# A change to a kernel

A Trainium2 kernel in Tile. Each change is traced through the code before it is run; then its result is given, and at the end why.

## The inputs

From the reference program:

~~~python
D_MODEL = 1024
BATCH = 1
SEQ = 2048
DEPTH = 2
GRID_W = 64
CHUNK = 128
Q_BLOCK = 128
D_A = D_MODEL // 2
H_A = 8
HD_A = D_A // H_A
D_B = D_MODEL // 2
HEAD_DIM = 64
H_B = D_B // HEAD_DIM
KV_HEADS = 2
Q_PER_KV = H_B // KV_HEADS
D_KV = KV_HEADS * HEAD_DIM
ROPE_AXIS_DIM = HEAD_DIM // 2
ROPE_THETA = 10000.0
EPS = 1e-6
SPLITS = (D_A, D_A, D_A, D_B, D_KV, D_KV, D_B)
D_IN = sum(SPLITS)
D_MIX = D_A + D_B
kernel_name = "hybrid_gmlp_axial_gqa_encoder"
_drawn_inputs = setup_inputs
def setup_inputs(seed: int = 0) -> dict:
    key = jax.random.key(seed)
    ks = jax.random.split(key, 12)
    f32 = jnp.float32
    x = jax.random.normal(ks[0], (BATCH, SEQ, D_MODEL), f32)
    w_in = jax.random.normal(ks[1], (DEPTH, D_MODEL, D_IN), f32) * D_MODEL ** -0.5
    w_out = jax.random.normal(ks[2], (DEPTH, D_MIX, D_MODEL), f32) * D_MIX ** -0.5
    pre_g = 1.0 + 0.05 * jax.random.normal(ks[3], (DEPTH, D_MODEL), f32)
    post_g = 1.0 + 0.05 * jax.random.normal(ks[4], (DEPTH, D_MODEL), f32)
    ln_a_g = 1.0 + 0.05 * jax.random.normal(ks[5], (DEPTH, D_A), f32)
    ln_a_b = 0.02 * jax.random.normal(ks[6], (DEPTH, D_A), f32)
    spatial_w = jax.random.normal(ks[7], (DEPTH, H_A, CHUNK, CHUNK), f32) * CHUNK ** -0.5
    spatial_b = 1.0 + 0.05 * jax.random.normal(ks[8], (DEPTH, H_A, CHUNK), f32)
    q_norm_g = 1.0 + 0.05 * jax.random.normal(ks[9], (DEPTH, HEAD_DIM), f32)
    k_norm_g = 1.0 + 0.05 * jax.random.normal(ks[10], (DEPTH, HEAD_DIM), f32)
    return {"x": x, "w_in": w_in, "w_out": w_out, "pre_g": pre_g, "post_g": post_g,
            "ln_a_g": ln_a_g, "ln_a_b": ln_a_b, "spatial_w": spatial_w, "spatial_b": spatial_b,
            "q_norm_g": q_norm_g, "k_norm_g": k_norm_g}
def setup_inputs(seed=0):
    import zlib
    import numpy as np
    out = dict(_drawn_inputs(seed))
    spreads = {}
    factors = {'ln_a_b': 3.579, 'q_norm_g': 8.0, 'k_norm_g': 8.0}
    for name, (base, spread) in spreads.items():
        noise = np.random.default_rng([zlib.crc32(name.encode()), seed]).standard_normal(out[name].shape)
        drawn = base * np.exp(spread * noise) if base else spread * noise
        out[name] = __import__('jax').numpy.asarray(drawn.astype(out[name].dtype))
    for name, factor in factors.items():
        out[name] = (out[name] * factor).astype(out[name].dtype)
    return out
~~~

## The kernel

This version passes the check below. Parts that the changes do not touch are left out, as marked.

~~~python
from contextlib import ExitStack
import concourse.bass as bass
import concourse.tile as tile
from concourse import bass_utils, mybir
from concourse.bass import ds, ts
from concourse.masks import make_identity
from concourse._compat import with_exitstack
F32 = mybir.dt.float32
F32R = mybir.dt.float32r
F16 = mybir.dt.float16
I32 = mybir.dt.int32
AF = mybir.ActivationFunctionType
# ... lines 13 to 15 left out
DRAM = bass.MemoryType.DRAM
P = 128
D = 1024
ND = D // P
GRP = 512
TPG = GRP // P
NH = 8
HD = 64
NKV = 2
EPS = 1e-6
WB = 256
C_U, C_VA, C_GA, C_Q, C_K, C_GB = 0, 512, 1024, 1536, 2048, 2304
RSQRT_MAGIC = float(0x5F3759DF)
# ... lines 29 to 31 left out
NORM_SCALE = -8192.0 / D ** 0.5
@with_exitstack
def encoder(ctx: ExitStack, tc, x, w_in, w_out, pre_g, post_g, ln_a_g, ln_a_b,
            spatial_w, spatial_b, q_norm_g, k_norm_g, rope, out):
    nc = tc.nc
    S = x.shape[1]
# ... lines 38 to 43 stand in the diff
    wp = ctx.enter_context(tc.tile_pool(name="wp", bufs=5))
    fp = ctx.enter_context(tc.tile_pool(name="fp", bufs=12))
    rowp = ctx.enter_context(tc.tile_pool(name="rowp", bufs=5))
    lay = ctx.enter_context(tc.tile_pool(name="lay", bufs=1))
    small = ctx.enter_context(tc.tile_pool(name="small", bufs=2))
    psum = ctx.enter_context(tc.tile_pool(name="psum", bufs=1, space=PSUM))
    dram = ctx.enter_context(tc.tile_pool(name="dram", bufs=1, space=DRAM))
# ... lines 51 to 53 left out
        return wp.tile(shape, dt, name=name, tag="w")
    def f_t(name, n=GRP, dt=F32):
        return fp.tile([P, n], dt, name=name, tag="f")
    def row_t(name, shape=(P, D), dt=F32):
        return rowp.tile(list(shape), dt, name=name, tag="row")
    def ps_t(name):
        return psum.tile([P, GRP], F32, name=name, tag="ps", bufs=8)
# ... lines 61 to 65 left out
            def f(*args, **kw):
                return tc.keep_in_program_order(call(*args, **kw))
            return f
    PE, ACT, DVE, POOL = Pinned(nc.tensor), Pinned(nc.scalar), Pinned(nc.vector), Pinned(nc.gpsimd)
    ident = const.tile([P, P], F32, name="ident")
    make_identity(nc, ident)
    ones1 = const.tile([1, P], F32, name="ones1")
    nc.vector.memset(ones1, 1.0)
    two = const.tile([P, 32], F32, name="two")
    nc.vector.memset(two, 2.0)
    ws_d = dram.tile([P, 2, NH * P], F32, name="ws_d")
    xn_d = [[dram.tile([P, D], F32, name=f"xn_{l}_{t}") for t in range(NT)] for l in range(DEPTH - 1)]
    q_d = [dram.tile([NH, 2, HD, GRP], F32, name=f"q_d{g}") for g in range(NG)]
# ... lines 79 to 84 stand in the diff
        return x[0, t * P:(t + 1) * P, :] if l == 0 else xn_d[l - 1][t]
    def x_dst(l, t):
        return out[0, t * P:(t + 1) * P, :] if l == DEPTH - 1 else xn_d[l][t]
    def rsqrt_steps(ms, n, tag, v):
        y = small.tile([P, n], F32, name="rs_y", tag=f"rs_y{tag}")
        t = small.tile([P, n], F32, name="rs_t", tag=f"rs_t{tag}")
        steps = [lambda: v.tensor_scalar(y.bitcast(I32), ms.bitcast(I32), -0.5, RSQRT_MAGIC, ALU.mult, ALU.add)]
        for _ in range(3):
            steps += [lambda: v.tensor_tensor(t, y, y, ALU.mult),
                      lambda: v.scalar_tensor_tensor(t, t, -0.5, ms, ALU.mult, ALU.mult),
                      lambda: v.scalar_tensor_tensor(y, t, 1.5, y, ALU.add, ALU.mult)]
        return y, steps
    def rsqrt_row_steps(ss, z, tag, v):
        m = small.tile([P, 1], F32, name="rs_m", tag=f"rs_m{tag}")
        t = small.tile([P, 1], F32, name="rs_t", tag=f"rs_t{tag}")
        steps = [lambda: v.tensor_scalar(m, ss[:, 0:1], ss[:, 1:2], D * EPS, ALU.add, ALU.add),
                 lambda: v.tensor_scalar(z.bitcast(I32), m.bitcast(I32), -0.5, RSQRT_MAGIC, ALU.mult, ALU.add)]
        for c in (-3.0, -12.0, -768.0):
            steps += [lambda: v.scalar_tensor_tensor(t, z, z, m, ALU.mult, ALU.mult),
                      lambda c=c: v.scalar_tensor_tensor(z, t, c, z, ALU.add, ALU.mult)]
        return steps
    def rsqrt(ms, n, tag):
        y, steps = rsqrt_steps(ms, n, tag, nc.vector)
        for f in steps:
# ... lines 109 to 112 left out
    class Background:
        def __init__(self):
            self.now = 0
            self.jobs = []
        def add(self, delay, f):
            self.jobs.append((self.now + delay, f))
            self.jobs.sort(key=lambda j: j[0])
        def tick(self):
            self.now += 1
            for _ in range(2):
                if self.jobs and self.jobs[0][0] <= self.now:
                    self.jobs.pop(0)[1]()
        def flush(self):
            while self.jobs:
                self.jobs.pop(0)[1]()
    bg = Background()
    PASSES = ((0, 0), (0, 1), (1, 0))
# ... lines 130 to 135 stand in the diff
            nc.sync.dma_start(self.g_pre, pre_g[self.l].rearrange("(t p) -> p t", p=P))
            self.w_kv = self.split_w(raw)
        def gains(self):
            l = self.l
            self.two = lay.tile([P, 32], F32, name="two_v")
            self.gain_q = lay.tile([P, 2, HD], F32, name="gain_q")
            self.gain_k = lay.tile([P, 2, HD], F32, name="gain_k")
            for gain, src in ((self.gain_k, k_norm_g), (self.gain_q, q_norm_g)):
                nc.sync.dma_start(gain[:, 0, :], src[l].partition_broadcast(P))
                gv = gain[:, 1, :].rearrange("p (a h i) -> p a h i", a=2, h=2)
                sv = src[l].rearrange("(a h i) -> a h i", a=2, h=2)
                for h in range(2):
                    nc.sync.dma_start(gv[:, :, h, :], sv[:, 1 - h, :].partition_broadcast(P))
            nc.vector.tensor_scalar_mul(self.gain_q, self.gain_q, HD ** -0.5)
        def spatial_weights(self):
            l = self.l
            self.lng = lay.tile([P, 4], F32, name="lng")
            nc.sync.dma_start(self.lng, ln_a_g[l].rearrange("(t p) -> p t", p=P))
            self.zbias = lay.tile([P, 4, P], F32, name="zbias")
            wsT = row_t("wsT")
            for hf in range(2):
                raw = f_t("fa")
                nc.sync.dma_start(raw.rearrange("p (g j) -> p g j", g=4),
                                  spatial_w[l, 4 * hf:4 * hf + 4].rearrange("g i j -> i g j"))
                hi = f_t("fh", dt=F32R)
                lo = f_t("fl", dt=F32R)
                def t(hf=hf, raw=raw, hi=hi, lo=lo):
                    ps = ps_t("pt")
                    for g in range(4):
                        PE.transpose(ps[:, g * P:(g + 1) * P], raw[:, g * P:(g + 1) * P], ident)
                    sl = slice(hf * GRP, (hf + 1) * GRP)
                    nc.vector.tensor_copy(wsT[:, sl], ps)
                    nc.scalar.copy(hi, wsT[:, sl])
                    nc.gpsimd.tensor_tensor(lo, wsT[:, sl], hi.bitcast(F32), ALU.subtract)
                    nc.sync.dma_start(ws_d[:, 0, sl], hi.bitcast(F32))
                    nc.sync.dma_start(ws_d[:, 1, sl], lo.bitcast(F32))
                bg.add(8 + 4 * hf, t)
            lnb = f_t("fb")
            nc.sync.dma_start(lnb, ln_a_b[l].partition_broadcast(P))
            sb = row_t("sb_row", (1, D))
            nc.sync.dma_start(sb, spatial_b[l:l + 1].rearrange("o g i -> o (g i)"))
            for c in range(4):
                def b(c=c):
                    ps = ps_t("pt")
                    PE.matmul(ps[:, 0:2 * P], lnb[:, c * P:(c + 1) * P], wsT[:, 2 * c * P:(2 * c + 2) * P],
                              start=True, stop=False)
                    PE.matmul(ps[:, 0:2 * P], ones1, sb[:, 2 * c * P:(2 * c + 2) * P], start=False, stop=True)
                    nc.vector.tensor_copy(self.zbias[0:HD, c, :], ps[0:HD, 0:P])
                    nc.vector.tensor_copy(self.zbias[HD:P, c, :], ps[HD:P, P:2 * P])
                bg.add(16 + 2 * c, b)
        def load_w(self, cols):
            raw = w_t([P, ND, WB], "w_raw", F32)
            n = WB // len(cols)
            for i, c in enumerate(cols):
                nc.sync.dma_start(raw[:, :, i * n:(i + 1) * n],
                                  w_in[self.l, :, c:c + n].rearrange("(d p) e -> p d e", p=P))
            return raw
        def split_w(self, raw):
            hi = w_t([P, ND, WB], "w_hi")
            lo = w_t([P, ND, WB], "w_lo")
            for d in range(ND):
                g = self.g_pre[:, d:d + 1]
                nc.scalar.activation(hi[:, d], raw[:, d], AF.Copy, scale=g)
                nc.vector.scalar_tensor_tensor(lo[:, d], raw[:, d], g, hi.bitcast(F32)[:, d],
                                               ALU.mult, ALU.subtract)
            return hi, lo
        def hT_jobs(self, g, tail=False):
            hT = [big_t([P, 2, ND // 2, GRP], "hT") for _ in range(2)]
            xs = [None] * TPG
# ... lines 205 to 222 stand in the diff
                        nc.scalar.activation(junk, xt[i], AF.Square, accum_out=parts[:, i:i + 1])
                    z = small.tile([P, 1], F32, name="rs_x", bufs=4)
                    for f in rsqrt_row_steps(parts, z, "x", nc.vector):
                        f()
                    for i in range(2):
                        nc.vector.tensor_scalar(xt[i], xt[i], z, 1.0 / NORM_SCALE, ALU.mult, ALU.mult)
                return f
            def trans(j, q):
                def f():
                    ps = ps_t("pt").rearrange("p (d t) -> p d t", d=4)
                    for d in range(4):
                        PE.transpose(ps[:, d, :], xs[j][q][:, d * P:(d + 1) * P], ident)
                    sl = slice(j * P, (j + 1) * P)
                    act.copy(hT[q][:, 0, :, sl], ps)
                    dve.tensor_tensor(hT[q][:, 1, :, sl], ps, hT[q].bitcast(F32)[:, 0, :, sl], ALU.subtract)
                return f
            return hT, [prep(j) for j in range(TPG)], [trans(j, q) for j in range(TPG) for q in range(2)]
        def proj_tok(self, hT, j, w, ps=None, c0=0):
            if ps is None:
                ps = ps_t("pp")
            n = 0
            for a, b in PASSES:
# ... lines 245 to 248 left out
                bg.tick()
            return ps
        def proj_ch(self, hT, w, c0):
            ps = ps_t("pp")
            n = 0
            for a, b in PASSES:
                for d in range(ND):
# ... lines 256 to 258 left out
                    if n % 4 == 0:
                        bg.tick()
            return ps
        def rope_rows(self, g, gain):
            cs = f_t("fa").rearrange("p (t a d) -> p t a d", t=TPG, a=2)
# ... lines 264 to 295 left out
        def do_kv(self, g, banks):
            k_st, k_lo, v_st, _ = self.kv
# ... lines 298 to 304 left out
            for i, kr in enumerate(krs):
                for j in range(2):
# ... lines 307 to 311 left out
                    def trans(t=t, kk=kk):
# ... lines 313 to 321 left out
        def do_q(self, g, banks, b):
            qrs = self.norm_rope([ps.rearrange("p (t h d) -> p t h d", t=2, d=HD) for ps in banks], 4,
                                 self.rope_rows(g, self.gain_q))
            for i, qr in enumerate(qrs):
                def trans(i=i, qr=qr):
# ... lines 327 to 340 left out
        def do_va(self, g, vs, ws):
# ... lines 342 to 349 left out
            for j, vh in enumerate(vs):
                nc.vector.tensor_scalar(vh, vh, mv[:, j, 0:1], rs[:, j:j + 1], ALU.subtract, ALU.mult)
                s = Obj()
                def split(s=s, vh=vh):
# ... lines 354 to 396 left out
        def scale_v(self):
            v_st, v_16 = self.kv[2:]
            v32 = v_st.bitcast(F32).rearrange("p t k d -> p (t k) d")[:, :, 0:HD]
            top = small.tile([P, 2], F32, name="v_top")
            row = small.tile([1, 1], F32, name="v_row")
            e = small.tile([P, 1], F32, name="v_exp")
# ... lines 403 to 405 left out
            def spread():
                ps = ps_t("pt")
                PE.transpose(ps[0:1, 0:P], top[:, 0:1], ident)
                nc.vector.tensor_reduce(row, ps[0:1, 0:P], AX.X, ALU.max)
                self.top = ps_t("pt")
                PE.matmul(self.top[:, 0:1], ones1, row, start=True, stop=True)
            def scale():
                nc.vector.tensor_copy(e, self.top[:, 0:1])
                ei = e.bitcast(I32)
                nc.vector.tensor_scalar(ei, ei, EXP_BITS, None, ALU.bitwise_and)
                nc.vector.tensor_scalar(ei, ei, float(64 << 23), None, ALU.max)
                nc.vector.tensor_scalar(ei, ei, -1.0, V_TOP, ALU.mult, ALU.add)
                nc.vector.tensor_scalar(self.two, two, e, None, ALU.mult)
            def apply(i):
                def f():
                    t = slice(4 * i, 4 * i + 4)
                    v = v_st[:, t].rearrange("p t k d -> p (t k d)")
                    for h in range(2):
                        sl = slice(h * GRP, (h + 1) * GRP)
                        nc.scalar.activation(v[:, sl], v.bitcast(F32)[:, sl], AF.Copy, scale=e)
                    nc.scalar.copy(v_16[:, t], v_st.bitcast(F32)[:, t, :, 0:HD])
                return f
            bg.add(4, spread)
            bg.add(6, scale)
            for i in range(NT // 4):
                bg.add(8 + i, apply(i))
        def run(self, kv, first, last_jobs, first_wo):
            self.kv = kv
            hTs = {0: first}
            halves = [list(range(h, min(h + HALF, NG))) for h in range(0, NG, HALF)]
            w_kv = self.w_kv
            for n, gs in enumerate(halves):
                if len(gs) > 1:
                    hTs[gs[1]], preps, trans = self.hT_jobs(gs[1])
                    for f in preps:
                        f()
                    for m, f in enumerate(trans):
                        bg.add(T_DELAY + 3 * m // 2, f)
                if n == 0:
# ... lines 445 to 450 stand in the diff
                    if i == len(gs) - 1:
                        w_next = self.split_w(raw)
                        raw = self.load_w([C_VA])
                    self.do_q(g, self.banked(hTs[g], w), 0)
                if n == 0:
                    self.spatial_weights()
                w = w_next
                for i, g in enumerate(gs):
# ... lines 459 to 465 left out
                ws = [row_t("ws", dt=F32R) for _ in range(2)]
# ... lines 467 to 470 left out
                for g in gs:
                    vs = []
                    for j in range(TPG):
                        ps = self.proj_tok(hTs[g], j, w[0])
                        self.proj_tok(hTs[g], j, w[1], ps, WB)
                        v = f_t("fv")
                        nc.scalar.copy(v, ps)
                        vs.append(v)
# ... lines 479 to 481 left out
                if n + 1 < len(halves):
                    blocks.append([C_K])
# ... lines 484 to 486 left out
                for b in range(2):
                    raw = self.load_w(blocks.pop(0))
                    for i, g in enumerate(gs):
# ... lines 490 to 493 left out
                for c in range(4):
                    raw = self.load_w(blocks.pop(0)) if blocks else None
                    for i, g in enumerate(gs):
                        if i == len(gs) - 1 and c == 3 and n + 1 < len(halves):
                            g2 = halves[n + 1][0]
                            hTs[g2], preps, trans = self.hT_jobs(g2)
                            for j in range(TPG):
                                preps[j]()
                            for m, f in enumerate(trans):
                                bg.add(6 + 2 * m, f)
# ... lines 504 to 507 left out
                            hTs[g] = None
                            first_wo()
                        if i == 0 and raw is not None:
                            w_next = self.split_w(raw)
                    w = w_next
                w_kv = w
                bg.flush()
    KK_DELAY = 12
    Q_DELAY = 12
    PRE = 8
    MAX_0 = 0
    SHARE_0 = 10
    SHARE = 10
    BEFORE = 2
    T_DELAY = 9
    VA_DELAY = 5
    LAG = 3
    LAG_LO = 3
    BATCH = 4
    N_HI = 4
# ... lines 528 to 541 stand in the diff
            def step(c, hf):
                def f():
                    if hf == 0:
                        step.raw = row_t("wo_raw")
                        nc.sync.dma_start(step.raw, w_out[l, c * P:(c + 1) * P, :])
                    sl = slice(hf * GRP, (hf + 1) * GRP)
                    hi = wo[0][c // 4][:, c % 4, sl]
                    act.copy(hi, step.raw[:, sl])
                    dve.tensor_tensor(wo[1][c // 4][:, c % 4, sl], step.raw[:, sl], hi.bitcast(F32), ALU.subtract)
                return f
            return [step(c, hf) for c in cs for hf in range(2)]
        units = [(qb, h) for qb in range(NG) for h in range(NH)]
        later = {}
        def at(k, f):
            later.setdefault(k, []).append(f)
        state = [Obj() for _ in units]
        pairs = [Obj() for _ in range(len(units) // 2)]
        def load_qm(u):
            qb, h = units[u]
            s = state[u]
            s.qm = f_t("q_m", dt=F32R)
            nc.sync.dma_start(s.qm.bitcast(F32), q_d[qb][h].rearrange("a d t -> (a d) t"))
            s.mx = small.tile([P, TPG, NG], F32, name="mx", bufs=3)
        def load_q(u):
            qb, h = units[u]
            s = state[u]
            s.qs = f_t("q_st", dt=F32R)
            nc.sync.dma_start(s.qs.bitcast(F32), q_d[qb][h].rearrange("a d t -> (a d) t"))
            s.q2 = f_t("q2", dt=F32R)
            nc.sync.dma_start(s.q2.bitcast(F32)[0:HD], q_d[qb][h, 0])
            nc.sync.dma_start(s.q2.bitcast(F32)[HD:HD + 1], m_d[qb][h:h + 1])
        def max_step(u, n, pe, dve):
            s = state[u]
            j, c = n // NG, n % NG
            kv = units[u][1] // (NH // NKV)
            ps = ps_t("pmax")
            pe.matmul(ps, s.qm[:, j * P:(j + 1) * P], k_st[:, kv, c * GRP:(c + 1) * GRP], start=True, stop=True)
            dve.tensor_reduce(s.mx[:, j, c:c + 1], ps, AX.X, ALU.max)
        def max_row(u, dve):
            s = state[u]
            s.m = small.tile([P, TPG], F32, name="m_neg", bufs=3)
            dve.tensor_reduce(s.m, s.mx, AX.X, ALU.max, negate=True)
        def stack_max(u, pe, act):
            s = state[u]
            qb, h = units[u]
            ps = ps_t("t2")
            pe.transpose(ps[0:TPG, 0:P], s.m, ident)
            rows = small.tile([TPG, P], F32R, name="m_rows")
            act.activation(rows, ps[0:TPG, 0:P], AF.Copy, bias=EXP_SHIFT)
            nc.sync.dma_start(m_d[qb][h].rearrange("(t p) -> t p", p=P), rows.bitcast(F32))
        def finish(u, k):
            qb, h = units[u]
            side = h % 2
            s, pr = state[u], pairs[u // 2]
            r, o = slice(side * HD, (side + 1) * HD), slice((1 - side) * HD, (2 - side) * HD)
            def half():
                if side == 0:
                    pr.o = f_t("o_pair")
                ACT.copy(pr.o[r], s.po[o])
            def whole():
                DVE.tensor_tensor(pr.o[r], s.po[r], pr.o[r], ALU.add)
            def den():
                s.pd = ps_t("pd")
                if u + 1 == len(units):
# ... lines 606 to 612 left out
            def den_rows():
                ACT.copy(s.acc_s[:, 0:P], s.pd[:, 0:P])
            def den_t():
                s.pd = ps_t("pd")
                PE.transpose(s.pd[:, 0:P], s.acc_s[:, 0:P], ident)
            def rden():
                s.rd = small.tile([P, TPG], F32, name="rden")
                DVE.reciprocal(s.rd, s.pd[:, 0:TPG] if u + 1 == len(units) else s.pd[:, 0:P:32])
# ... lines 621 to 638 stand in the diff
                    PE.transpose(pr.pg[:, j * P:(j + 1) * P], pr.gb[:, j, :], ident)
            def mul():
                DVE.tensor_tensor(pr.o, pr.pg, pr.o, ALU.mult)
            def split():
# ... lines 643 to 658 stand in the diff
            seq = []
            for j in range(TPG):
                s = Obj()
                def load(s=s, j=j):
                    s.y = w_t([P, ND, 2, P], "y_t")
                    nc.sync.dma_start(s.y.bitcast(F32)[:, 0:4], y_d[NG - 1][:, 0:4, :, j * P:(j + 1) * P])
                    s.o = row_t("o_t")
                def mm(n, c, a, b, hf, s=s):
                    def f():
                        if n == 0:
                            s.ps = ps_t("pout")
                        PE.matmul(s.ps, s.y[:, c, a, :], wo[b][0][:, c, hf * GRP:(hf + 1) * GRP],
                                  start=(n == 0), stop=(n == 11))
                    return f
                def evac(hf, s=s, j=j):
                    def f():
                        ACT.copy(s.o[:, hf * GRP:(hf + 1) * GRP], s.ps)
                        if hf == 1:
                            nc.sync.dma_start(a_d[j], s.o)
                    return f
                body = []
                for hf in range(2):
                    mms = [(c, a, b) for c in range(4) for a, b in PASSES]
                    body += [mm(n, *m, hf) for n, m in enumerate(mms)] + [evac(hf)]
                seq.append((load, body))
            order = [seq[0][0]] + [lambda: None] * 4
            for j in range(TPG):
                if j + 1 < TPG:
                    order.append(seq[j + 1][0])
                order += seq[j][1]
            return order
        def product(s, lhs, c, b, hf, start, stop):
            PE.matmul(s.ps[hf], lhs, wo[b][c // 4][:, c % 4, hf * GRP:(hf + 1) * GRP], start=start, stop=stop)
        def out_steps(qb):
            loads, bodies = [], []
            for j in range(TPG):
# ... lines 695 to 697 left out
                def load(s=s, j=j):
                    s.y = w_t([P, ND, 2, P], "y_t")
                    for cs in (slice(0, 4), slice(4, ND)):
                        nc.sync.dma_start(s.y.bitcast(F32)[:, cs], y_d[qb][:, cs, :, j * P:(j + 1) * P])
                def begin(s=s, t=t):
# ... lines 703 to 705 left out
                    s.ss = small.tile([P, 2], F32, name="ss_o", bufs=4)
                def mm(n, c, a, b, s, hf):
                    def f():
                        if n == 0:
                            s.ps[hf] = ps_t("pout")
                        product(s, s.y[:, c, a, :], c, b, hf, n == 0, n == 3 * ND - 1)
                    return f
                def evac(s, hf, t):
                    def f():
                        ACT.copy(s.o[:, hf * GRP:(hf + 1) * GRP], s.ps[hf])
                        ACT.activation(s.ps[hf], s.ps[hf], AF.Square, accum_out=s.ss[:, hf:hf + 1])
                        if hf == 1:
                            post_queue.extend(post_steps(s, t))
# ... lines 719 to 731 left out
        def last_steps():
# ... lines 733 to 736 left out
                def f():
                    y = w_t([P, ND, 2, P], "y_t").rearrange("p c a t -> p (c a t)")[:, 0:3 * 4 * P]
                    y = y.rearrange("p (c a t) -> p c a t", c=3, a=2)
                    nc.sync.dma_start(y.bitcast(F32), y_d[qb][:, 4:ND - 1, :, i * 2 * P:(i + 1) * 2 * P])
                    for k in range(2):
                        s = tiles[2 * i + k]
                        s.y = y[:, :, :, k * P:(k + 1) * P]
                        s.ps = [None, None]
                return f
            def load_part(i):
                def f():
                    while post_queue:
                        post_queue.pop(0)()
                    for j in (2 * i, 2 * i + 1):
                        tiles[j].o = row_t("o_t")
                        nc.sync.dma_start(tiles[j].o, a_d[j])
                        tiles[j].ss = small.tile([P, 2], F32, name="ss_o", bufs=4)
                return f
            def load_x(i):
                def f():
                    x = w_t([P, 2, D], "x_w", F32)
                    for k in range(2):
                        tiles[2 * i + k].x = x[:, k]
                        nc.sync.dma_start(x[:, k], x_src(l, qb * TPG + 2 * i + k))
                return f
            def mm(s, hf, n, c, a, b, stop):
                def f():
                    if n == 0:
                        s.ps[hf] = ps_t("pout")
                    product(s, s.y[:, c - 4, a, :], c, b, hf, n == 0, stop)
                return f
            def rest(s, j, hf):
                def f():
                    if j >= held:
                        s.ps[hf] = ps_t("pout")
                    for n, (a, b) in enumerate(PASSES):
                        product(s, last_y[a][:, j * P:(j + 1) * P], ND - 1, b, hf, n == 0 and j >= held, n == 2)
                return f
            def add(s, hf):
                def f():
                    o = s.o[:, hf * GRP:(hf + 1) * GRP]
                    DVE.tensor_tensor(o, s.ps[hf], o, ALU.add)
                return f
            def square(s, hf):
                def f():
                    ACT.activation(s.ps[hf], s.o[:, hf * GRP:(hf + 1) * GRP], AF.Square,
                                   accum_out=s.ss[:, hf:hf + 1])
                return f
            def post(i):
                def f():
                    both = [post_steps(tiles[j], qb * TPG + j, last=True) for j in (2 * i, 2 * i + 1)]
                    for pair in zip(*both):
                        post_queue.extend(pair)
                return f
            seq = []
            for j, s in enumerate(tiles):
                for hf in range(2):
                    mms = [(c, a, b) for c in range(4, ND - 1) for a, b in PASSES]
                    seq += [mm(s, hf, n, *m, j >= held and n == 8) for n, m in enumerate(mms)]
                    if j >= held:
                        seq.append(add(s, hf))
                    if j == 0:
                        seq.append([load_y(1), load_part(1)][hf])
            seq.append(load_part(0))
            seq += [None, load_x(0), load_x(1)]
            for j, s in enumerate(tiles):
                for hf in range(2):
                    seq += [rest(s, j, hf), add(s, hf), square(s, hf)]
                if j % 2 == 1:
                    seq.append(post(j // 2))
            return load_y(0), seq
        def post_steps(s, t, last=False):
            z = small.tile([P, 1], F32, name="rs_o", bufs=4)
            def gain(i):
                sl = slice(i * WB, (i + 1) * WB)
                return lambda: POOL.tensor_tensor(s.o[:, sl], s.o[:, sl], g_post[:, sl], ALU.mult)
            def add(hf):
# ... lines 814 to 825 stand in the diff
        fill_to = NH * NT
        pre = min(PRE, len(units) - 2)
        steps = TPG * NG
        base = min(MAX_0, pre * NT - 2 * NT)
        span = ((len(units) - 1) * NT - 16 - base) // (len(units) - pre)
        def before():
            n0 = 0
            for u in range(pre):
                bg.add(max(n0 - 10, 0), lambda u=u: load_qm(u))
                for n in range(steps):
                    bg.add(n0 + 4 + n, lambda u=u, n=n: max_step(u, n, PE, nc.vector))
                bg.add(n0 + steps + 6, lambda u=u: max_row(u, nc.vector))
                bg.add(n0 + steps + 8, lambda u=u: stack_max(u, PE, nc.scalar))
                n0 += steps
            bg.add(n0 + 4, lambda: load_q(0))
# ... lines 841 to 846 stand in the diff
        his = w_t([P, N_HI, GRP], "p_hi")
        fs = w_t([P, N_F, GRP], "p_f", F32)
        los = w_t([P, N_LO, GRP], "p_lo", F16)
        def p_hi(k):
            return his[:, k % N_HI]
# ... lines 852 to 855 left out
        for n, f in enumerate(wout_steps(range(4, ND), ACT, DVE)):
            at(12 + 12 * n, f)
        at(1, lambda: fill.extend(part_steps()))
        for u in range(1, len(units)):
            at(u * NT - 10, lambda u=u: load_q(u))
        for u in range(pre, len(units)):
            k0 = base + (u - pre) * span
            if k0 >= 8:
                at(k0 - 8, lambda u=u: load_qm(u))
            for n in range(steps):
                at(k0 + n * span // steps, lambda u=u, n=n: max_step(u, n, PE, DVE))
            at(k0 + span + 1, lambda u=u: max_row(u, DVE))
            at(k0 + span + 3, lambda u=u: stack_max(u, PE, ACT))
        def load_gb(u):
            qb, h = units[u]
            pairs[u // 2].gb = f_t("gb").rearrange("p (t e) -> p t e", t=TPG)
            nc.sync.dma_start(pairs[u // 2].gb, gb_d[qb][:, :, (h // 2) * P:(h // 2 + 1) * P])
        def pop_fill(n):
            for _ in range(n):
                if fill and fill[0] is None:
                    if not last_y:
                        return
                    fill.pop(0)
                if fill:
                    fill.pop(0)()
        def weight(k):
            return 2 if k >= total - 2 * NT else 1
        end = total + LAG_LO
        def sub_lo(k, engine):
            engine.tensor_tensor(p_lo(k), p_f(k), p_hi(k).bitcast(F32), ALU.subtract)
        def dve_share(k):
            n = SHARE_0 if k < NH * NT else SHARE
            return k * n // 100 != (k + 1) * n // 100
        def begin_last():
            nonlocal fill_to
            assert not fill
# ... lines 892 to 900 stand in the diff
                kv = units[u][1] // (NH // NKV)
                if i == 0 and units[u][1] % 2 == 0:
                    load_gb(u)
                ss = slice(i * P, (i + 1) * P)
                sp = ps_t("sp")
                PE.matmul(sp, k_st[:, kv, ss], s.qs, start=True, stop=False)
                PE.matmul(sp, k_lo[0:HD + 1, kv, ss], s.q2[0:HD + 1], start=False, stop=True)
                ACT.activation(p_hi(k), sp, AF.Exp)
                ACT.activation(p_f(k), sp, AF.Exp)
                if not dve_share(k):
                    sub_lo(k, POOL)
            for _ in range(2):
                if post_queue:
                    post_queue.pop(0)()
            kb = k - 1
            if 0 <= kb < total:
                u, i = kb // NT, kb % NT
                s = state[u]
                if i == 1:
                    s.acc = f_t("acc") if ACC_SBUF else ps_t("acc")
                    DVE.tensor_tensor(s.acc, p_f(kb - 1), p_f(kb), ALU.add)
                elif 1 < i < NT - 1:
                    DVE.tensor_tensor(s.acc, s.acc, p_f(kb), ALU.add)
                elif i == NT - 1:
                    s.acc_s = f_t("acc_s")
                    DVE.tensor_tensor(s.acc_s, s.acc, p_f(kb), ALU.add)
            if 0 <= kb < total and dve_share(kb):
                sub_lo(kb, DVE)
# ... lines 929 to 935 stand in the diff
            kb = k - LAG
            if 0 <= kb < total:
                u, i = kb // NT, kb % NT
                s = state[u]
                kv = units[u][1] // (NH // NKV)
                if i == 0:
                    s.po = ps_t("po")
                PE.matmul(s.po, v_st[:, i, kv, :], p_hi(kb), start=(i == 0), stop=False)
            kb = k - LAG_LO
            if 0 <= kb < total:
                u, i = kb // NT, kb % NT
                s = state[u]
                kv = units[u][1] // (NH // NKV)
                if i % BATCH == BATCH - 1:
                    for n in range(i - BATCH + 1, i + 1):
                        half = slice(n % 2 * HD, (n % 2 + 1) * HD)
                        PE.matmul(s.po[half], v_16[:, n, kv, :], p_lo(kb - i + n), start=False, stop=(n >= NT - 2))
                if i == NT - 1:
                    finish(u, k + 1)
                    if units[u][1] == NH - 1 and u + 1 < len(units):
                        fill_to = min(k + 10 + NH * NT, total - LAST_0)
                        at(k + 16, lambda qb=units[u][0]: fill.extend(out_steps(qb)))
        assert not later
# ... lines 959 to 977 stand in the diff
    for j in range(TPG):
# ... lines 979 to 990 stand in the diff
            pass
_INS = ['x', 'w_in', 'w_out', 'pre_g', 'post_g', 'ln_a_g', 'ln_a_b', 'spatial_w', 'spatial_b',
        'q_norm_g', 'k_norm_g']
def _rope_table(seq):
# ... lines 995 to 998 left out
    for p in (pos // 64, pos % 64):
        ang = p.astype(np.float32)[:, None] * inv[None, :]
        parts.append((np.cos(ang), np.sin(ang)))
# ... lines 1002 to 1004 left out
def kernel(**inputs):
# ... lines 1006 to 1014 left out
    given.append(("rope", _rope_table(shape[1])))
    for name, a in given:
        arrays[f"in_{name}_dram"] = a
        args.append(nc.dram_tensor(f"in_{name}_dram", a.shape, _mybir.dt.from_np(a.dtype), kind="ExternalInput").ap())
    args.append(nc.dram_tensor("out_0_dram", shape, _mybir.dt.float32, kind="ExternalOutput").ap())
# ... lines 1020 to 1023 left out
~~~

## The check

Each version is built for the chip and then run in the instruction-level simulator with its race detector on. The run must end, and the outputs must be finite and agree with the reference within bounds. A version can fail by a data race, a semaphore race, a deadlock, NaN or inf, wrong values, a read of memory that it has not written, or a refusal by the build. The simulator fills memory that was never written with NaN and refuses most reads of bytes that still belong to an earlier tile. Tile gives a tile its slot at its first write; tiles of one tag take their slots in the order in which the code first writes them, while other ready work may be reordered; a deadlock over slots is found when the kernel is built.

## Change 1, to the kernel above

~~~diff
--- before.py
+++ after.py
@@ -38,6 +38,7 @@
     DEPTH = w_in.shape[0]
     NT = S // P
     NG = S // GRP
+    HN = 2
     HALF = min(2, NG)
     const = ctx.enter_context(tc.tile_pool(name="const", bufs=1))
     big = ctx.enter_context(tc.tile_pool(name="big", bufs=7))
@@ -79,6 +80,7 @@
     m_d = [dram.tile([NH, GRP], F32, name=f"m_d{g}") for g in range(NG)]
     gb_d = [dram.tile([P, TPG, NH * HD], F32, name=f"gb_d{g}") for g in range(NG)]
     y_d = [dram.tile([P, ND, 2, GRP], F32, name=f"y_d{g}") for g in range(NG)]
+    h_d = [dram.tile([P, D], F32, name=f"h_d{t}") for t in range(HN * TPG)]
     a_d = [dram.tile([P, D], F32, name=f"a_d{j}") for j in range(TPG)]
     z_d = [dram.tile([P, 4, GRP], F32, name=f"z_d{g}") for g in range(NG)]
     def x_src(l, t):
@@ -130,6 +132,7 @@
     class Project:
         def __init__(self, l):
             self.l = l
+            self.stores = []
         def begin(self):
             self.g_pre = lay.tile([P, ND], F32, name="g_pre", bufs=2)
             raw = self.load_w([C_K])
@@ -205,18 +208,16 @@
             act, dve = (ACT, DVE) if tail else (nc.scalar, nc.vector)
             def prep(j):
                 def f():
-                    if tail:
-                        xt = [f_t("x_h") for _ in range(2)]
-                    else:
-                        row = row_t("x_t")
-                        xt = [row[:, 0:GRP], row[:, GRP:D]]
-                    xs[j] = xt
-                    src = x_src(self.l, g * TPG + j)
-                    if tail:
+                    done = self.l > 0 and g < HN
+                    src = h_d[g * TPG + j] if done else x_src(self.l, g * TPG + j)
+                    if done:
+                        xs[j] = xt = [f_t("x_h") for _ in range(2)]
                         for i in range(2):
                             nc.sync.dma_start(xt[i], src[:, i * GRP:(i + 1) * GRP])
-                    else:
-                        nc.sync.dma_start(row, src)
+                        return
+                    row = row_t("x_t")
+                    xs[j] = xt = [row[:, 0:GRP], row[:, GRP:D]]
+                    nc.sync.dma_start(row, src)
                     junk = ps_t("sq")
                     parts = small.tile([P, 2], F32, name="ss_x", bufs=4)
                     for i in range(2):
@@ -445,6 +446,10 @@
                     self.gains()
                 w = self.split_w(self.load_w([C_Q]))
                 for i, g in enumerate(gs):
+                    if i == ST:
+                        for f in self.stores:
+                            f()
+                        self.stores = []
                     if i == len(gs) - 1:
                         raw = self.load_w([C_Q + WB])
                     self.do_kv(g, self.banked(hTs[g], w_kv))
@@ -528,14 +533,26 @@
     N_F = 4
     N_LO = 8
     ACC_SBUF = 1
-    LAST_0 = 7
-    LAST_1 = 8
+    LAST_0 = 5
+    LAST_1 = 12
+    LP_A = 4
+    LP_B = 5
+    LP_C = 20
+    ST = 0
+    SA = 1
+    SB = 3
+    TA = 1
+    TB = 6
+    TC = 2
+    TD = 3
+    TE = 2
+    TF = 2
+    TG = 100
+    TH = 0
     def attend(l, kv, nxt):
         k_st, k_lo, v_st, v_16 = kv
-        g_post = row_t("g_post")
-        nc.sync.dma_start(g_post, post_g[l].partition_broadcast(P))
-        nc.gpsimd.tensor_scalar_mul(g_post, g_post, 1.0 / NORM_SCALE)
         wo = [[], []]
+        g_post = None
         def wout_steps(cs, act, dve):
             for b in range(2):
                 wo[b].append(big_t([P, ND // 2, D], "wo"))
@@ -621,18 +638,6 @@
             def gate():
                 gv = pr.gb[:, :, r]
                 DVE.tensor_tensor(gv, gv, s.rd.unsqueeze(2).broadcast_to([P, TPG, HD]), ALU.mult)
-            at(k, half)
-            at(k, whole)
-            at(k + 3, den)
-            d = 0
-            if u + 1 < len(units):
-                at(k + 4, den_rows)
-                at(k + 6, den_t)
-                d = 3
-            at(k + 4 + d, rden)
-            at(k + 5 + d, gate)
-            if side == 0:
-                return
             def gate_t():
                 pr.pg = ps_t("pg")
                 for j in range(TPG):
@@ -643,16 +648,29 @@
                 y_hi = f_t("y_hi", dt=F32R)
                 y_lo = f_t("y_lo", dt=F32R)
                 ACT.copy(y_hi, pr.o)
-                POOL.tensor_tensor(y_lo, pr.o, y_hi.bitcast(F32), ALU.subtract)
+                (DVE if u + 1 == len(units) else POOL).tensor_tensor(y_lo, pr.o, y_hi.bitcast(F32), ALU.subtract)
                 if (qb, h) == units[-1]:
                     last_y.extend([y_hi, y_lo])
                     return
                 c = 4 + h // 2
                 nc.sync.dma_start(y_d[qb][:, c, 0], y_hi.bitcast(F32))
                 nc.sync.dma_start(y_d[qb][:, c, 1], y_lo.bitcast(F32))
-            at(k + 8 + d, gate_t)
-            at(k + 9 + d, mul)
-            at(k + 10 + d, split)
+            if u + 1 == len(units):
+                for n, f in ((0, den), (1, rden), (1, gate), (1, half), (1, whole), (2, gate_t), (2, mul), (2, split)):
+                    at(k + n, f)
+                return
+            at(k, half)
+            at(k, whole)
+            at(k + 3, den)
+            at(k + 4, den_rows)
+            at(k + 6, den_t)
+            at(k + 7, rden)
+            at(k + 8, gate)
+            if side == 0:
+                return
+            at(k + 11, gate_t)
+            at(k + 12, mul)
+            at(k + 13, split)
         post_queue = []
         last_y = []
         def part_steps():
@@ -814,12 +832,28 @@
                 def f():
                     sl = slice(hf * GRP, (hf + 1) * GRP)
                     DVE.scalar_tensor_tensor(s.o[:, sl], s.o[:, sl], z, s.x[:, sl], ALU.mult, ALU.add)
-                    if last:
+                    if last and nxt is None:
                         nc.sync.dma_start(x_dst(l, t)[:, sl], s.o[:, sl])
                 return f
             steps = [gain(i) for i in range(D // WB)] + rsqrt_row_steps(s.ss, z, "o", DVE) + [add(0), add(1)]
+            def store():
+                nc.sync.dma_start(x_dst(l, t), s.o)
             if not last:
-                steps.append(lambda: nc.sync.dma_start(x_dst(l, t), s.o))
+                steps.append(store)
+            elif nxt is not None:
+                nxt.stores.append(store)
+            if nxt is not None and t < HN * TPG:
+                ss = small.tile([P, 2], F32, name="ss_o", bufs=4)
+                zh = small.tile([P, 1], F32, name="rs_o", bufs=4)
+                def square(hf):
+                    sl = slice(hf * GRP, (hf + 1) * GRP)
+                    return lambda: ACT.activation(s.x[:, sl], s.o[:, sl], AF.Square, accum_out=ss[:, hf:hf + 1])
+                def scale(hf):
+                    sl = slice(hf * GRP, (hf + 1) * GRP)
+                    return lambda: DVE.tensor_scalar(s.x[:, sl], s.o[:, sl], zh, 1.0 / NORM_SCALE,
+                                                     ALU.mult, ALU.mult)
+                steps += [square(0), square(1)] + rsqrt_row_steps(ss, zh, "o", DVE) + [scale(0), scale(1)]
+                steps.append(lambda: nc.sync.dma_start(h_d[t], s.x))
             return steps
         total = len(units) * NT
         fill = []
@@ -841,6 +875,10 @@
             if base < 8:
                 bg.add(n0 + 4, lambda: load_qm(pre))
         def first_wo():
+            nonlocal g_post
+            g_post = row_t("g_post")
+            nc.sync.dma_start(g_post, post_g[l].partition_broadcast(P))
+            nc.scalar.mul(g_post, g_post, 1.0 / NORM_SCALE)
             for f in wout_steps(range(4), nc.scalar, nc.vector):
                 f()
         yield before, first_wo
@@ -892,9 +930,11 @@
             fill.extend(last)
             fill_to = end + LAST_1
         load, last = last_steps()
+        if nxt is not None:
+            at(end + TD, nxt.begin)
         at(total - LAST_0 - 7, load)
         at(total - LAST_0, begin_last)
-        for k in range(end + 12):
+        for k in range(end + 4):
             if k < total:
                 u, i = k // NT, k % NT
                 s = state[u]
@@ -929,7 +969,7 @@
             for f in later.pop(k, []):
                 f()
             if k >= end:
-                pop_fill(6)
+                pop_fill((LP_A, LP_B, LP_C)[min(k - end, 2)])
             elif fill:
                 room = sum(weight(q) for q in range(k, max(k + 1, fill_to)))
                 pop_fill(-(-len(fill) * weight(k) // room))
@@ -959,19 +999,25 @@
         if nxt is not None:
             nxt.first, preps, trans = nxt.hT_jobs(0, True)
             for j in range(TPG):
-                bg.add(2 + 2 * j, preps[j])
-                bg.add(12 + 7 * j, trans[2 * j])
-                bg.add(14 + 7 * j, trans[2 * j + 1])
-            bg.add(4, nxt.begin)
+                bg.add(TA + j, preps[j])
+                bg.add(TB + 2 * TC * j, trans[2 * j])
+                bg.add(TB + 2 * TC * j + TC, trans[2 * j + 1])
         n = 0
-        while fill or post_queue:
+        while fill:
             pop_fill(1)
             n += 1
-            if n % 4 == 0:
+            if n % TE == 0:
                 bg.tick()
-            for _ in range(2):
+            for _ in range(TF):
+                if post_queue and len(fill) < TG:
+                    post_queue.pop(0)()
+        while bg.jobs:
+            bg.tick()
+            for _ in range(TH):
                 if post_queue:
                     post_queue.pop(0)()
+        while post_queue:
+            post_queue.pop(0)()
         bg.flush()
     layers = [Project(l) for l in range(DEPTH)]
     layers[0].first, preps, trans = layers[0].hT_jobs(0)
@@ -979,12 +1025,15 @@
         preps[j]()
         if j == 1:
             layers[0].begin()
-    for f in trans:
+    for f in trans[:2]:
         f()
+    for m, f in enumerate(trans[2:]):
+        bg.add(SA + SB * (m // 2) , f)
     for l in range(DEPTH):
         kv = [big_t([P, NKV, S], "k_st"), big_t([P, NKV, S], "k_lo"), big_t([P, NT, NKV, 2 * HD], "v_st")]
         kv.append(lay.tile([P, NT, NKV, HD], F16, name="v_16"))
-        nc.gpsimd.memset(kv[1].bitcast(F32)[HD:HD + 1], 1.0)
+        nc.sync.dma_start(kv[1].bitcast(F32)[HD:HD + 1].rearrange("p k (n i) -> p (k n) i", i=P),
+                          ones1.unsqueeze(1).broadcast_to([1, NKV * S // P, P]))
         att = attend(l, kv, layers[l + 1] if l + 1 < DEPTH else None)
         layers[l].run(kv, layers[l].first, *next(att))
         for _ in att:
~~~

### Trace

1. Hunks in order.
   - `HN = 2`; eight DRAM tiles `h_d`, each `[P, D]`; `self.stores`.
   - `prep`: layer 1 groups 0 and 1 load `h_d` into two `x_h` tiles (tag `f`, 12 slots). All other groups use `row_t("x_t")` (tag `row`, 5 slots) and `ps_t("sq")` (tag `ps`, 8 slots).
   - `run`: deferred stores are issued at `i == ST`.
   - Constants `LAST_0`, `LAST_1`, `LP_*`, `S*`, `T*`; `g_post` moves into `first_wo`.
   - `finish`: a separate order for the last unit, with `y_lo` on DVE there.
   - `post_steps`: deferred stores and a normalised copy into `h_d`.
   - The main loop ends at `end + 4`, with new pop rates; `nxt.begin` moves to `end + 3`; the tail drains differently.
   - Layer 0: only `trans[:2]` run at once, the other six go to `bg`; the ones row of `k_lo` comes by DMA.

2. `h_d`: who writes it before the read? `post_steps` adds its lines for `t < HN * TPG`, so t = 0..7, which are blocks 0 and 1. After `add(0), add(1)` it squares `s.o` into `s.x`, forms `zh`, writes `s.x = s.o * zh / NORM_SCALE` and stores it. These are the same operations as `prep`, with `D * EPS` in the same helper. The residual in `s.x` has been consumed by `add` before. Blocks 0 and 1 run through `fill` in iterations well before the tail, and `load_part` empties `post_queue`. The reads at `src = h_d[g * TPG + j]` come later under the same names. Closed.

3. Deferred stores: `nxt.stores.append(store)` applies to t = 12..15 of layer 0. Four `o_t` rows stay live. Layer 1 groups 0 and 1 take `f` tiles, and `g_post` is no longer claimed when `attend` starts. The stores run at n = 0, i = 0, before `spatial_weights` claims `wsT` and before group 3 is read. The last layer keeps its direct store by `if last and nxt is None`. Closed.

4. `g_post`: `first_wo` assigns it under `nonlocal`, with the binding `g_post = None` in `attend`. The lambdas in `gain` read the name when called, after the projection phase. A constant multiply on ScalarE is legal. Closed.

5. Last unit: total = 512, end = 515. `finish` is called at k = 514 with argument 515, so its jobs fall at 515, 516 and 517, and `nxt.begin` at 518. The loop covers 515..518, so `assert not later` holds. Within a list, `den` precedes `rden`, `gate` and `gate_t`, and `half` precedes `whole` and `mul`. Unit 30 ends at 499 + 13 = 512. `last_y` is filled at 517 before `pop_fill`. Closed.

6. `load` at 512 - 5 - 7 = 500 reads `y_d[3][:, 4:7]`. The pair for c = 6 finishes with unit 29, argument 483, split at 496. The store precedes the load in the code. `fill_to` is capped at 507, so `fill` is empty when `begin_last` asserts it. Closed.

7. DMA for the ones row: the destination is `[1, 32, 128]` on partition 64, contiguous since 16 × 128 = S. The source is a broadcast of `ones1`, F32 to F32. The Trainium skill, "DMA: Bandwidth & Descriptors", permits a source that repeats, and partition 64 comes from dim 0. Closed.

8. Tail `f` tiles: eight `x_h` plus `y_hi` and `y_lo` make 10 of 12. Group 1 of layer 1 has eight `x_h` at once; their transposes fall at ticks 9, 10, 12, 13, 15, 16, 18, 19, ahead of the key transposes at delay 12 after `do_kv(0)`. Part of `do_kv` is left out, so its own count of `f` tiles cannot be formed.

9. Layer 0 start, data order. `bg` gets the transposes of j = 1, 2, 3 at ticks 1, 4, 7. `proj_tok` ticks once per pass, three times per call. If `banked` goes through j in order, j = 1 is projected after tick 3, j = 2 after tick 6, j = 3 after tick 9. Each `hT` slice is written before it is read. Its body is left out, but the delays fit.

10. Layer 0 start, slots. Do the rows suffice? Call the rows of group 0 x0..x3 and of group 1 x4..x7. `layers[0].first` writes x0..x3. `for f in trans[:2]` reads x0 only. Then `run` is entered. `HALF` = 2, so `gs` = [0, 1], and `for f in preps: f()` executes at once for group 1. No tick lies between: `next(att)` goes only to its `yield`, and `begin` only loads and splits weights.
    - x4 takes the fifth slot.
    - x5 takes the slot of x0, released by the two transposes already issued.
    - x6 needs a slot held by x1, x2 or x3, whose last readers are the deferred transposes.

11. Can the deferred transpose of x1 run while x6 waits? The row DMA and the ScalarE square are not pinned, and on the `row` tag alone PE's order has nothing blocked in front of it. On the `row` tag alone the scheduler could go past x6. But `prep` also has `junk = ps_t("sq")`, first written by `nc.scalar.activation(junk, xt[i], AF.Square, ...)`. That puts the `sq` of x6 in the tag `ps`, written in the code before the `ps_t("pt")` of the deferred transposes.

12. Tiles of one tag are first written in code order. So:
    - the `pt` of x1 waits for the first write of the `sq` of x6;
    - that square reads x6, whose DMA waits for a row slot;
    - the slot comes free only after both transposes of x1 (or of x2 or x3) into later `pt` tiles.
    The wait closes on itself. Having eight PSUM banks does not help, because the order and not the bank count blocks it. The first `pp` bank of `proj_tok` stands behind the same `sq`.

13. Does an earlier release break the cycle? Before the change all eight transposes were issued ahead of `run`, so x0..x3 were free by then. The freed `g_post` row adds only one slot: five slots serve x0..x3 and x4, and the one early release serves x5. Two rows, x6 and x7, remain unserved. `done` is false for layer 0, so no `f` tiles replace them.

14. Weighing: the `h_d` path, the stores, the last-unit order and the ones row all close. The deferred layer 0 transposes meet the immediate preparations of group 1 with only five rows, and the tag order of `ps` turns that shortage into a cycle, met at the very start and on every schedule that keeps tag order. The forecast is a deadlock over slots, found at build. The remaining doubt is how strictly the builder holds later `ps` tiles behind a blocked one.

Verdict before the run: it deadlocks (chance of passing: 30 in 100).

### Result

The version deadlocked.

~~~text
DeadlockException: Deadlock detected!
Tile x_t_298 (needed by I-299, InstDMACopy from kernel.py::220) is waiting for a slot of tag 'row' of pool 'rowp' (bufs=5); all of that tag's slots are held by x_t_160, x_t_201, x_t_220, x_t_260, x_t_279.
Tile gain_k_15548 (needed by I-15549, InstDMACopy from kernel.py::147) is waiting for a slot of tag 'gain_k' (without tag= or offset=, a tile's tag is its name) of pool 'lay' (bufs=1); all of that tag's slots are held by gain_k_338.
Tile gain_q_15547 (needed by I-15552, InstDMACopy from kernel.py::147) is waiting for a slot of tag 'gain_q' (without tag= or offset=, a tile's tag is its name) of pool 'lay' (bufs=1); all of that tag's slots are held by gain_q_337.
Tile lng_16323 (needed by I-16324, InstDMACopy from kernel.py::156) is waiting for a slot of tag 'lng' (without tag= or offset=, a tile's tag is its name) of pool 'lay' (bufs=1); all of that tag's slots are held by lng_1151.
Tile w_hi_970 (needed by I-972, InstActivation from kernel.py::201) is waiting for a slot of tag 'w' of pool 'wp' (bufs=5); all of that tag's slots are held by w_hi_183, w_hi_348, w_lo_184, w_lo_349, w_raw_773.
If the tiles on a line above must be live at the same time, raise bufs= for their tag or give some of them another tag.
  line 1069, in kernel: with _tile.TileContext(nc) as tc:
~~~

## Trying a fix

Steps 10 to 13 found it. `x_t_298` is the row of x6, the third `preps` call of group 1. The five slots are held by x1, x2, x3 (`x_t_160`, `x_t_201`, `x_t_220`) and x4, x5. A repair must issue x6 and x7 after deferred transposes.

~~~diff
--- before.py
+++ after.py
@@ -439,6 +439,9 @@
                 if len(gs) > 1:
                     hTs[gs[1]], preps, trans = self.hT_jobs(gs[1])
-                    for f in preps:
-                        f()
+                    for j, f in enumerate(preps):
+                        if self.l == 0 and n == 0 and j > 1:
+                            bg.add(SA + SB * (j - 2) + 1, f)
+                        else:
+                            f()
                     for m, f in enumerate(trans):
                         bg.add(T_DELAY + 3 * m // 2, f)
~~~

The background now runs x1's transposes at tick 1, x6's preparation at 2, x2's transposes at 4, x7's preparation at 5 and x3's transposes at 7. Each row finds a slot whose readers stand earlier in the code, and so does each `sq`. Group 1's own transposes for these rows start at tick 15. The order inside the left-out `banked`, and the `f` tiles of layer 1 beside eight `x_h`, remain the risks. Chance of passing: 77 in 100.

The patched version passed the check.

The patch passed, and it moves only the preparations of x6 and x7 of layer 0 and leaves the five row slots as they were, so claiming those two rows ahead of the deferred transposes caused the stop; the patched version was not run on a chip. It cures the fault and keeps the deferred transposes, `h_d` and the new tail, but x6 and x7 are no longer loaded ahead of the first tick. "must issue x6 and x7 after deferred transposes" is too strong: more slots, or more early transposes, were not tried. The forecast's risks rested on left-out lines.

## Why change 1 failed

The check states that tiles of one tag are first written in code order. A slot stays held until its tile's last reader has run. So a row must not be claimed ahead, in the code, of the readers that free its slot when they need a tile of another tag that stands behind a writer blocked by that row. Before the change the full loop `for f in trans` ran ahead of `run`, which had freed x0 to x3. The closing edge through `ps` follows from that order and the printed lines of `prep` and `trans`; the message itself prints no `ps` line.

On a chip. The build stops while the instructions are being ordered, so no program exists and nothing reaches a chip.

The trace in hindsight. The forecast was right. Steps 10 to 13 decided it, and the five holders and one waiting `x_t` agree with the `row` count. One figure in step 5 is false, without effect on the forecast: unit 30 is h = 6, so `side` is 0 and `finish` returns after `at(k + 8, gate)`; its last job falls at 499 + 8 = 507, not 512. Steps 8 and 9 rested on left-out lines of `do_kv` and `banked`; the patched version built and passed with the same delays, so neither hid a second fault there. Step 14's doubt, how strictly later `ps` tiles stay behind a blocked one, is settled only so far as the build did stop.

To carry over. When a change defers the readers of tiles into a background queue, list the tiles of that tag that are claimed before the first tick, leave out those whose readers are all issued by then, and compare the number left with `bufs`; then check whether the deferred readers need a tile of another tag that stands behind a blocked writer.
